# MoE tail of a two-layer transformer trunk: PSUM accumulation flags in the expert scatter, and the order of steps in the router prologue

A Trainium2 kernel in Tile, reviewed for correctness before it was run.

## The reference

~~~python
import math
import jax
import jax.numpy as jnp
from jax import lax
import numpy as np
D_MODEL = 1024
BATCH = 1
SEQ = 256
DEPTH = 2
HEAD_DIM = 64
N_HEADS_A = 8
N_KV_A = 2
HPG_A = N_HEADS_A // N_KV_A
N_HEADS_B = 8
N_HEADS = N_HEADS_A + N_HEADS_B
WIDTH_A = N_HEADS_A * HEAD_DIM
WIDTH_B = N_HEADS_B * HEAD_DIM
MIX_WIDTH = WIDTH_A + WIDTH_B
KV_A = N_KV_A * HEAD_DIM
IN_SPLITS = (WIDTH_A, KV_A, KV_A, KV_A, KV_A, KV_A, KV_A, N_HEADS_A * 3, WIDTH_B, WIDTH_B, WIDTH_B)
IN_WIDTH = sum(IN_SPLITS)
CMP_LEN = 32
CMP_STRIDE = 16
CMP_HIDDEN = 256
SEL_BLOCK = 64
SEL_TOPK = 16
WIN_A = 512
NSA_QBLOCK = 64
DIL_PAIRS = ((128, 1), (512, 4), (2048, 16))
N_BUCKETS = 32
MAX_DISTANCE = 2048
D_FF = 2816
N_EXPERTS = 8
TOP_K = 2
D_FF_EXPERT = 3584
MOE_CHUNK = 256
RMS_EPS = 1e-6
NEG = -1e30
SCALE = HEAD_DIM ** -0.5
kernel_name = 'hymba_nsa_dilated_moe_trunk'
def rmsnorm(x, g):
    xf = x.astype(jnp.float32)
    y = xf * lax.rsqrt(jnp.mean(xf * xf, axis=-1, keepdims=True) + RMS_EPS)
    return (y * g.astype(jnp.float32)).astype(x.dtype)
def t5_bucket(dist):
    dist = jnp.maximum(dist, 0)
    max_exact = N_BUCKETS // 2
    scaled = jnp.log(jnp.maximum(dist, 1).astype(jnp.float32) / max_exact) / math.log(MAX_DISTANCE / max_exact)
    large = jnp.minimum(max_exact + (scaled * (N_BUCKETS - max_exact)).astype(jnp.int32), N_BUCKETS - 1)
    return jnp.where(dist < max_exact, dist, large)
def masked_softmax(s, mask):
    p = jax.nn.softmax(jnp.where(mask, s, NEG), axis=-1)
    return jnp.where(mask, p, 0.0)
def swiglu(h, w_gate, w_up, w_down):
    return (jax.nn.silu(h @ w_gate) * (h @ w_up)) @ w_down
def compress_tokens(kv, pos_emb, w1, b1, w2):
    B, S, G, dh = kv.shape
    n_cmp = (S - CMP_LEN) // CMP_STRIDE + 1
    idx = jnp.arange(n_cmp)[:, None] * CMP_STRIDE + jnp.arange(CMP_LEN)[None, :]
    blocks = kv[:, idx] + pos_emb[:, None, :]
    flat = blocks.transpose(0, 3, 1, 2, 4).reshape(B, G, n_cmp, CMP_LEN * dh)
    return jax.nn.gelu(flat @ w1 + b1) @ w2
def nsa_mixer(q, k_c, v_c, k_s, v_s, k_w, v_w, gate_logits, q_norm, k_norm,
              cmp_pos, cmp_w1, cmp_b1, cmp_w2, tbl):
    B, S = q.shape[0], q.shape[1]
    G, H, dh, QA = N_KV_A, HPG_A, HEAD_DIM, NSA_QBLOCK
    qh = rmsnorm(q, q_norm).reshape(B, S, G, H, dh).transpose(0, 2, 3, 1, 4)
    kc = rmsnorm(compress_tokens(k_c, cmp_pos[0], cmp_w1[0], cmp_b1[0], cmp_w2[0]), k_norm[0])
    vc = compress_tokens(v_c, cmp_pos[1], cmp_w1[1], cmp_b1[1], cmp_w2[1])
    n_cmp = kc.shape[2]
    n_sb = S // SEL_BLOCK
    ks = rmsnorm(k_s, k_norm[1]).reshape(B, n_sb, SEL_BLOCK, G, dh).transpose(0, 3, 1, 2, 4)
    vs = v_s.reshape(B, n_sb, SEL_BLOCK, G, dh).transpose(0, 3, 1, 2, 4)
    pad = ((0, 0), (0, 0), (WIN_A, 0), (0, 0))
    kw = jnp.pad(rmsnorm(k_w, k_norm[2]).transpose(0, 2, 1, 3), pad)
    vw = jnp.pad(v_w.transpose(0, 2, 1, 3), pad)
    gates = jax.nn.sigmoid(gate_logits.astype(jnp.float32)).reshape(B, S, G, H, 3).transpose(0, 2, 3, 1, 4)
    tbl_g = tbl.reshape(G, H, N_BUCKETS)
    c_start = jnp.arange(n_cmp)[:, None] * CMP_STRIDE
    s_start = jnp.arange(n_sb)[None, :] * SEL_BLOCK
    overlap = jnp.clip(jnp.minimum(c_start + CMP_LEN, s_start + SEL_BLOCK) - jnp.maximum(c_start, s_start), 0, None)
    overlap = overlap.astype(jnp.float32) / CMP_LEN
    c_end = jnp.arange(n_cmp) * CMP_STRIDE + CMP_LEN - 1
    blk_j = jnp.arange(n_sb)
    k_sel = min(SEL_TOPK, n_sb)
    b_ix = jnp.arange(B)[:, None, None, None]
    g_ix = jnp.arange(G)[None, :, None, None]
    g5 = jnp.arange(G)[None, :, None, None, None]
    h5 = jnp.arange(H)[None, None, :, None, None]
    def block(i):
        t0 = i * QA
        t = t0 + jnp.arange(QA)
        qi = lax.dynamic_slice_in_dim(qh, t0, QA, axis=3)
        dist_c = t[:, None] - c_end[None, :]
        bias_c = tbl[:, t5_bucket(dist_c)].reshape(G, H, QA, n_cmp)
        s_c = jnp.einsum('bghqd,bgnd->bghqn', qi, kc).astype(jnp.float32) * SCALE + bias_c
        p_c = masked_softmax(s_c, dist_c >= 0)
        o_c = jnp.einsum('bghqn,bgnd->bghqd', p_c, vc)
        imp = jnp.einsum('bghqn,nj->bgqj', p_c, overlap)
        cur = t // SEL_BLOCK
        forced = (blk_j[None, :] == 0) | (blk_j[None, :] == cur[:, None]) | (blk_j[None, :] == cur[:, None] - 1)
        future = blk_j[None, :] * SEL_BLOCK > t[:, None]
        imp = jnp.where(forced, 1e6, jnp.where(future, -1e6, imp))
        _, sel = lax.top_k(imp, k_sel)
        k_g = ks[b_ix, g_ix, sel].reshape(B, G, QA, k_sel * SEL_BLOCK, dh)
        v_g = vs[b_ix, g_ix, sel].reshape(B, G, QA, k_sel * SEL_BLOCK, dh)
        pos = (sel[..., None] * SEL_BLOCK + jnp.arange(SEL_BLOCK)).reshape(B, G, QA, k_sel * SEL_BLOCK)
        dist_s = t[:, None] - pos
        bias_s = tbl_g[g5, h5, t5_bucket(dist_s)[:, :, None]]
        s_s = jnp.einsum('bghqd,bgqnd->bghqn', qi, k_g).astype(jnp.float32) * SCALE + bias_s
        p_s = masked_softmax(s_s, (dist_s >= 0)[:, :, None])
        o_s = jnp.einsum('bghqn,bgqnd->bghqd', p_s, v_g)
        k_wi = lax.dynamic_slice_in_dim(kw, t0, WIN_A + QA, axis=2)
        v_wi = lax.dynamic_slice_in_dim(vw, t0, WIN_A + QA, axis=2)
        pos_w = t0 - WIN_A + jnp.arange(WIN_A + QA)
        dist_w = t[:, None] - pos_w[None, :]
        mask_w = (dist_w >= 0) & (dist_w < WIN_A) & (pos_w[None, :] >= 0)
        bias_w = tbl[:, t5_bucket(dist_w)].reshape(G, H, QA, WIN_A + QA)
        s_w = jnp.einsum('bghqd,bgkd->bghqk', qi, k_wi).astype(jnp.float32) * SCALE + bias_w
        p_w = masked_softmax(s_w, mask_w)
        o_w = jnp.einsum('bghqk,bgkd->bghqd', p_w, v_wi)
        g = lax.dynamic_slice_in_dim(gates, t0, QA, axis=3)
        return g[..., 0:1] * o_c + g[..., 1:2] * o_s + g[..., 2:3] * o_w
    out = lax.map(block, jnp.arange(S // QA))
    return out.transpose(1, 0, 4, 2, 3, 5).reshape(B, S, WIDTH_A).astype(q.dtype)
def dilated_branch(q, k, v, tbl, window, dil):
    B, S, H, dh = q.shape
    L = S // dil
    band = window // dil
    nb = -(-L // band)
    Lp = nb * band
    def to_blocks(a):
        a = a.reshape(B, L, dil, H, dh).transpose(0, 2, 3, 1, 4)
        a = jnp.pad(a, ((0, 0), (0, 0), (0, 0), (0, Lp - L), (0, 0)))
        return a.reshape(B, dil, H, nb, band, dh)
    def with_prev(a):
        prev = jnp.pad(a[:, :, :, :-1], ((0, 0), (0, 0), (0, 0), (1, 0), (0, 0), (0, 0)))
        return jnp.concatenate([prev, a], axis=4)
    qb = to_blocks(q)
    kk = with_prev(to_blocks(k))
    vv = with_prev(to_blocks(v))
    a_ix = jnp.arange(band)[:, None]
    c_ix = jnp.arange(2 * band)[None, :]
    n = band + a_ix - c_ix
    key_idx = (jnp.arange(nb)[:, None, None] - 1) * band + c_ix[None]
    mask = (n >= 0) & (n <= band) & (key_idx >= 0)
    bias = tbl[:, t5_bucket(n * dil)]
    s = jnp.einsum('brhnqd,brhnkd->brhnqk', qb, kk).astype(jnp.float32) * SCALE + bias[:, None]
    s = jnp.where(mask, s, NEG)
    m = jnp.max(s, axis=-1, keepdims=True)
    e = jnp.exp(s - m)
    den = jnp.sum(e, axis=-1)
    o = jnp.einsum('brhnqk,brhnkd->brhnqd', e, vv) / den[..., None]
    lse = m[..., 0] + jnp.log(den)
    o = o.reshape(B, dil, H, Lp, dh)[:, :, :, :L].transpose(0, 3, 1, 2, 4).reshape(B, S, H, dh)
    lse = lse.reshape(B, dil, H, Lp)[..., :L].transpose(0, 3, 1, 2).reshape(B, S, H)
    return o, lse
def dilated_mixer(q, k, v, q_norm, k_norm, tbl):
    B, S = q.shape[0], q.shape[1]
    qn = rmsnorm(q, q_norm)
    kn = rmsnorm(k, k_norm)
    outs, lses = [], []
    for window, dil in DIL_PAIRS:
        o, lse = dilated_branch(qn, kn, v, tbl, window, dil)
        outs.append(o)
        lses.append(lse)
    w = jax.nn.softmax(jnp.stack(lses), axis=0)
    o = jnp.einsum('ibsh,ibshd->bshd', w, jnp.stack(outs))
    return o.reshape(B, S, WIDTH_B).astype(q.dtype)
def moe_swiglu(h, router_w, w_gate, w_up, w_down):
    B, S, D = h.shape
    hf = h.reshape(-1, D)
    N = hf.shape[0]
    NK = N * TOP_K
    logits = (hf @ router_w).astype(jnp.float32)
    top_logit, top_e = lax.top_k(logits, TOP_K)
    gate = jax.nn.softmax(top_logit, axis=-1)
    e_flat = top_e.reshape(-1)
    tok_flat = jnp.arange(NK) // TOP_K
    order = jnp.argsort(e_flat)
    e_sorted = e_flat[order]
    counts = jnp.bincount(e_flat, length=N_EXPERTS)
    padded = (counts + MOE_CHUNK - 1) // MOE_CHUNK * MOE_CHUNK
    start = jnp.cumsum(counts) - counts
    pend = jnp.cumsum(padded)
    pstart = pend - padded
    dest = pstart[e_sorted] + jnp.arange(NK) - start[e_sorted]
    n_chunks = -(-NK // MOE_CHUNK) + N_EXPERTS
    rows = n_chunks * MOE_CHUNK
    row_tok = jnp.zeros((rows,), jnp.int32).at[dest].set(tok_flat[order])
    row_gate = jnp.zeros((rows,), jnp.float32).at[dest].set(gate.reshape(-1)[order])
    chunk_e = jnp.minimum(jnp.sum(jnp.arange(n_chunks)[:, None] * MOE_CHUNK >= pend[None, :], axis=1), N_EXPERTS - 1)
    def run_chunk(args):
        tok, e = args
        return swiglu(hf[tok], w_gate[e], w_up[e], w_down[e])
    y = lax.map(run_chunk, (row_tok.reshape(n_chunks, MOE_CHUNK), chunk_e))
    out = jnp.zeros((N, D), jnp.float32).at[row_tok].add(y.reshape(rows, D).astype(jnp.float32) * row_gate[:, None])
    return out.astype(h.dtype).reshape(B, S, D)
def setup_inputs(seed: int = 0) -> dict:
    key = jax.random.key(seed)
    k = jax.random.split(key, 24)
    n_dense = (DEPTH + 1) // 2
    n_moe = DEPTH // 2
    def nrm(kk, shape, scale):
        return jax.random.normal(kk, shape, jnp.float32) * scale
    def gain(kk, shape):
        return 1.0 + 0.02 * jax.random.normal(kk, shape, jnp.float32)
    return {
        'x': nrm(k[0], (BATCH, SEQ, D_MODEL), 1.0),
        'rel_bias': nrm(k[1], (N_BUCKETS, N_HEADS), 0.5),
        'attn_norm': gain(k[2], (DEPTH, D_MODEL)),
        'w_in': nrm(k[3], (DEPTH, D_MODEL, IN_WIDTH), D_MODEL ** -0.5),
        'nsa_q_norm': gain(k[4], (DEPTH, HEAD_DIM)),
        'nsa_k_norm': gain(k[5], (DEPTH, 3, HEAD_DIM)),
        'cmp_pos': nrm(k[6], (DEPTH, 2, CMP_LEN, HEAD_DIM), 0.1),
        'cmp_w1': nrm(k[7], (DEPTH, 2, CMP_LEN * HEAD_DIM, CMP_HIDDEN), (CMP_LEN * HEAD_DIM) ** -0.5),
        'cmp_b1': nrm(k[8], (DEPTH, 2, CMP_HIDDEN), 0.01),
        'cmp_w2': nrm(k[9], (DEPTH, 2, CMP_HIDDEN, HEAD_DIM), CMP_HIDDEN ** -0.5),
        'dil_q_norm': gain(k[10], (DEPTH, HEAD_DIM)),
        'dil_k_norm': gain(k[11], (DEPTH, HEAD_DIM)),
        'out_norm': gain(k[12], (DEPTH, MIX_WIDTH)),
        'w_out': nrm(k[13], (DEPTH, MIX_WIDTH, D_MODEL), MIX_WIDTH ** -0.5),
        'ffn_norm': gain(k[14], (DEPTH, D_MODEL)),
        'ffn_w_gate': nrm(k[15], (n_dense, D_MODEL, D_FF), D_MODEL ** -0.5),
        'ffn_w_up': nrm(k[16], (n_dense, D_MODEL, D_FF), D_MODEL ** -0.5),
        'ffn_w_down': nrm(k[17], (n_dense, D_FF, D_MODEL), D_FF ** -0.5),
        'router_w': nrm(k[18], (n_moe, D_MODEL, N_EXPERTS), D_MODEL ** -0.5),
        'exp_w_gate': nrm(k[19], (n_moe, N_EXPERTS, D_MODEL, D_FF_EXPERT), D_MODEL ** -0.5),
        'exp_w_up': nrm(k[20], (n_moe, N_EXPERTS, D_MODEL, D_FF_EXPERT), D_MODEL ** -0.5),
        'exp_w_down': nrm(k[21], (n_moe, N_EXPERTS, D_FF_EXPERT, D_MODEL), D_FF_EXPERT ** -0.5),
    }
def reference(x, rel_bias, attn_norm, w_in, nsa_q_norm, nsa_k_norm, cmp_pos, cmp_w1, cmp_b1, cmp_w2,
              dil_q_norm, dil_k_norm, out_norm, w_out, ffn_norm, ffn_w_gate, ffn_w_up, ffn_w_down,
              router_w, exp_w_gate, exp_w_up, exp_w_down):
    B, S, _ = x.shape
    tbl = rel_bias.astype(jnp.float32).T
    tbl_a = tbl[:N_HEADS_A]
    tbl_b = tbl[N_HEADS_A:]
    split_points = [int(v) for v in np.cumsum(IN_SPLITS)[:-1]]
    def heads(a):
        return a.reshape(B, S, -1, HEAD_DIM)
    h = x
    for layer in range(DEPTH):
        u = rmsnorm(h, attn_norm[layer])
        proj = u @ w_in[layer]
        qa, kca, vca, ksa, vsa, kwa, vwa, ga, qb, kb, vb = jnp.split(proj, split_points, axis=-1)
        o_a = nsa_mixer(heads(qa), heads(kca), heads(vca), heads(ksa), heads(vsa), heads(kwa), heads(vwa), ga,
                        nsa_q_norm[layer], nsa_k_norm[layer], cmp_pos[layer], cmp_w1[layer], cmp_b1[layer],
                        cmp_w2[layer], tbl_a)
        o_b = dilated_mixer(heads(qb), heads(kb), heads(vb), dil_q_norm[layer], dil_k_norm[layer], tbl_b)
        o = jnp.concatenate([rmsnorm(o_a, out_norm[layer, :WIDTH_A]), rmsnorm(o_b, out_norm[layer, WIDTH_A:])], axis=-1)
        h = h + o @ w_out[layer]
        v = rmsnorm(h, ffn_norm[layer])
        if layer % 2 == 0:
            h = h + swiglu(v, ffn_w_gate[layer // 2], ffn_w_up[layer // 2], ffn_w_down[layer // 2])
        else:
            h = h + moe_swiglu(v, router_w[layer // 2], exp_w_gate[layer // 2], exp_w_up[layer // 2], exp_w_down[layer // 2])
    return h
_drawn_inputs = setup_inputs
def setup_inputs(seed=0):
    import zlib
    import numpy as np
    out = dict(_drawn_inputs(seed))
    spreads = {}
    factors = {'nsa_k_norm': 3.559, 'cmp_b1': 3.361, 'dil_q_norm': 2.712, 'dil_k_norm': 3.335}
    for name, (base, spread) in spreads.items():
        noise = np.random.default_rng([zlib.crc32(name.encode()), seed]).standard_normal(out[name].shape)
        drawn = base * np.exp(spread * noise) if base else spread * noise
        out[name] = jnp.asarray(drawn.astype(out[name].dtype))
    for name, factor in factors.items():
        out[name] = (out[name] * factor).astype(out[name].dtype)
    return out
~~~

## The kernel before

This version deadlocked:

~~~text
DeadlockException: Deadlock detected!
Tile raw_4835 (needed by I-4836, InstDMACopy from kernel.py::59) is waiting for a slot of tag 'raw' (without tag= or offset=, a tile's tag is its name) of pool 'main' (bufs=4); all of that tag's slots are held by raw_4751, raw_4753, raw_4755, raw_4757.
Tile ga_4819 (needed by I-4820, InstMatmult from kernel.py::748) is waiting for a slot of tag 'tr' of pool 'ps' (bufs=2); all of that tag's slots are held by count_4796, ga_4807.
If the tiles on a line above must be live at the same time, raise bufs= for their tag or give some of them another tag.
  line 1137, in kernel: with _tile.TileContext(nc) as tc:
~~~

Parts that the change does not touch are left out, as marked.

~~~python
import math
from contextlib import ExitStack
import numpy as np
import concourse.bass as bass
import concourse.tile as tile
from concourse import mybir
from concourse._compat import with_exitstack
F32 = mybir.dt.float32
F32R = mybir.dt.float32r
BF16 = mybir.dt.bfloat16
I32 = mybir.dt.int32
U32 = mybir.dt.uint32
AF = mybir.ActivationFunctionType
ALU = mybir.AluOpType
AX = mybir.AxisListType
PSUM = bass.MemoryType.PSUM
DRAM = bass.MemoryType.DRAM
S = 256
NT = 2
D = 1024
KD = 8
L = 2
HD = 64
DFF = 2816
KFF = DFF // 128
NE = 8
FE = 3584
EPS = 1e-6
BIG = 1e30
NCMP = 15
W_A = 1304
GELU_C = math.sqrt(2.0 / math.pi)
C_ID, C_TRI, C_IOTA, C_BDM, C_VALID, C_END = 0, 128, 256, 386, 394, 396
R_AN, R_FN, R_ON, R_POS, R_B1, R_END = 0, 16, 32, 48, 112, 120
W1_AFTER = 0
MM, TR, ACC = 3, 2, 2
COMPRESS_FIRST = False
SQ = 2
PER = 1
N_RAW, N_PART = 4, 5
DEEP = N_RAW + 5
N_HI, N_LO = 4, 3
class Weights:
# ... lines 44 to 51 left out
    def load(self, upto):
        while self.loaded < min(upto, len(self.specs)):
            src, nk, w = self.specs[self.loaded]
            if self.loaded in self.spare:
                t = self.raw_pool.tile([128, 2048], F32, name="raw", tag=self.spare[self.loaded])
            else:
                t = self.raw_pool.tile([128, 2048], F32, name="raw", tag="raw", bufs=self.n_raw)
# ... lines 59 to 75 left out
    def take(self):
# ... lines 77 to 79 left out
        for k in range(0, nk, step):
            m = min(step, nk - k)
            src = raw[:, k:k + m, :].rearrange("p k w -> p (k w)")
            hi = self.part_pool.tile([128, 1024], F32R, name="whi", tag="whi", bufs=self.n_part)
            lo = self.part_pool.tile([128, 1024], F32R, name="wlo", tag="wlo", bufs=self.n_part)
# ... lines 85 to 87 left out
class Flow:
# ... lines 89 to 93 left out
    def hi(self):
        ws = self.ws
        if ws.used < len(ws.specs):
            raw, nk, w = ws.next_raw()
            src = raw.rearrange("p k w -> p (k w)")
            hi = self.pool.tile([128, 2048], F32R, name="whi", tag="ehi", bufs=N_HI)
            ws.nc.scalar.activation(hi, src, AF.Copy)
            self.his.append((src, hi, nk, w))
    def lo(self):
        if self.his:
            src, hi, nk, w = self.his.pop(0)
            lo = self.pool.tile([128, 2048], F32R, name="wlo", tag="elo", bufs=N_LO)
# ... lines 106 to 112 left out
def trunk_kernel(ctx: ExitStack, tc: tile.TileContext, T: dict, out: bass.AP):
    nc = tc.nc
    pe, act, dve, pool, sp = nc.tensor, nc.scalar, nc.vector, nc.gpsimd, nc.sync
    const = ctx.enter_context(tc.tile_pool(name="const", bufs=1))
    main = ctx.enter_context(tc.tile_pool(name="main", bufs=1))
    ps = ctx.enter_context(tc.tile_pool(name="ps", bufs=2, space=PSUM))
    dram = ctx.enter_context(tc.tile_pool(name="dram", bufs=1, space=DRAM))
    def bank(tag, bufs, name):
        return ps.tile([128, 512], F32, name=name, tag=tag, bufs=bufs)
# ... lines 122 to 129 left out
    BANKS_A = (tr_bank,)
    BANKS_B = (tr_bank, cmp_bank)
# ... lines 132 to 136 left out
    A_CHUNKS = [(512, 512), (1024, 280), (0, 512)]
    B_CHUNKS = [(512, 512), (0, 512), (1024, 512)]
    FFN_CHUNKS = [(c, min(512, DFF - c)) for c in range(0, DFF, 512)]
    MOE_CHUNKS = [(c, 512) for c in range(0, FE, 512)]
    for l in range(L):
# ... lines 142 to 145 left out
        for i, (c0, cw) in enumerate(B_CHUNKS):
            cols(w, 0, 4, W_A + c0, cw)
            cols(w, 4, 4, W_A + c0, cw)
            if i == W1_AFTER:
                w1_at.append(len(specs))
                for q in range(2):
                    for v in range(2):
                        cols(T["cmp_w1"][l, v], q * 8, 8, 0, 256)
                        plain.add(len(specs) - 1)
        w = T["w_out"][l]
        for k0 in (0, 4):
# ... lines 157 to 166 left out
        else:
            seq = [(e, c) for e in range(NE) for c in range(len(MOE_CHUNKS))]
            first = len(specs)
            for i in range(len(seq) + 1):
                if i < len(seq):
                    e, c = seq[i]
                    for w in (T["exp_w_gate"][l // 2, e], T["exp_w_up"][l // 2, e]):
# ... lines 174 to 180 left out
    ws = Weights(nc, specs, plain, main, parts_scope.enter_context(tc.tile_pool(name="parts", bufs=1)), N_RAW, N_PART)
    later = ("x6", "x5", "x3", "x7", "x4")
    ws.spare = {i: later[(i - first) % DEEP - N_RAW] for i in range(first, len(specs)) if (i - first) % DEEP >= N_RAW}
    h = [main.tile([128, D], F32, name=f"h{t}") for t in range(NT)]
    vec0 = const.tile([R_FN, 128], F32, name="vec0")
    sp.dma_start(out=vec0, in_=T["attn_norm"].rearrange("l (k p) -> (l k) p", p=128))
    cc = const.tile([128, C_END], F32, name="cc")
# ... lines 188 to 200 left out
    def columns(vec, name):
# ... lines 202 to 204 left out
        v = const.tile([128, n], F32, name=name)
# ... lines 206 to 213 left out
    def late_constants():
        vec1 = const.tile([R_END - R_FN, 128], F32, name="vec1")
# ... lines 216 to 221 left out
        vec2 = const.tile([12, 2, HD], F32, name="vec2")
# ... lines 223 to 227 left out
        relb = const.tile([32, 16], F32, name="relb")
        pool.dma_start(out=relb, in_=T["rel_bias"])
        w2 = const.tile([128, L * 2, 2, HD], F32, name="w2")
        pool.dma_start(out=w2, in_=T["cmp_w2"].rearrange("l v (u p) d -> p (l v) u d", p=128))
        wr = const.tile([128, KD, NE], F32, name="wr")
# ... lines 233 to 235 left out
        hg = const.tile([128, 12], F32, name="hg")
        act.activation(hg, tv2[:, :12], AF.Copy)
        qg = const.tile([128, 12], F32, name="qg")
        dve.tensor_scalar(out=qg, in0=hg, scalar1=-(HD ** -0.5), scalar2=None, op0=ALU.mult)
        return hg, qg, relb, w2, wr
    ones = const.tile([128, 128], BF16, name="ones")
    dve.memset(ones, 1.0)
    before = const.tile([128, 128], BF16, name="before")
    dve.tensor_copy(before, tri)
    scr = dram.tile([16, 512], F32, name="scr")
    def bias_rows(apool):
        oh = apool.tile([32, 512], F32, name="oh", tag="ns", bufs=2)
        pool.dma_start(out=oh, in_=T["c_onehot"])
        cn = apool.tile([16, 512], F32, name="cn", tag="ns", bufs=2)
# ... lines 250 to 252 left out
        rv = apool.tile([16, 512], F32, name="rv", tag="pt", bufs=2)
        dve.scalar_tensor_tensor(out=rv, in0=b[0:16, :], scalar=-1.0, in1=cn, op0=ALU.mult, op1=ALU.add)
        sp.dma_start(out=scr, in_=rv)
    def rsqrt(ms, shape, name):
        y = main.tile(shape, F32, name=f"y_{name}", tag="rs_y_" + name, bufs=2)
        w = main.tile(shape, F32, name=f"w_{name}", tag="rs_w_" + name)
        ish = main.tile(shape, I32, name=f"i_{name}", tag="rs_i_" + name)
# ... lines 260 to 267 left out
    def mean_eps(ss, shape, n, name):
        ms = main.tile(shape, F32, name=f"ms_{name}", tag="rs_m_" + name, bufs=2)
        dve.tensor_scalar(out=ms, in0=ss, scalar1=1.0 / n, scalar2=EPS, op0=ALU.mult, op1=ALU.add)
        return ms
    def row_rstd(src, n, name):
        ss = main.tile([128, NT], F32, name="ss", tag="ss_" + name, bufs=2)
        for t in range(NT):
            junk = main.tile([128, D], BF16, name="junk", tag="junk")
# ... lines 276 to 285 left out
    def transpose_split(src, row, l, hi, lo, ks):
        for i in range(0, len(ks), 2):
            b = tr_bank("ut").rearrange("p (k t) -> p k t", k=2)
            for j in range(2):
# ... lines 290 to 317 left out
    def parts():
        hi = main.tile([128, KD, S], F32R, name="uhi", tag="uhi")
        lo = main.tile([128, KD, S], F32R, name="ulo", tag="ulo")
        return hi, lo
    def column_groups(c, fine):
        return [(0, 256), (256, 256)] if fine and c == 1 else [(0, 512)]
    def out_banks(bank, cw):
        if cw == 512:
# ... lines 326 to 338 left out
    def attention(l, apool, hi, lo, following):
        ta = [main.tile([128, 4, 384], F32, name=f"ta{g}", tag=f"x{g}") for g in range(2)]
        tb = main.tile([128, 8, 256], F32, name="tb", tag="x3")
        xp = [apool.tile([128, 16, 2, 16], F32, name=f"xp{i}", tag=f"xp{i}") for i in range(2)]
        cp = [apool.tile([128, 8, 16], F32, name=f"cp{i}") for i in range(NT)]
# ... lines 344 to 355 left out
        qv = main.tile([128, 2, NT, 512], F32, name="qv", tag="x7")
        qa, vb = qv[:, 0], qv[:, 1]
        pa = main.tile([128, NT, W_A - 512], F32, name="pa", tag="x6")
        pb = main.tile([128, NT, 1024], F32, name="pb", tag="x5")
# ... lines 360 to 366 left out
        def head_rstd(src, n, name, scale=None):
            ss = apool.tile([128, NT, n], F32, name="hss", tag="hss_" + name)
            for t in range(NT):
                sq = apool.tile([128, 512], F32, name="sq", tag="sq", bufs=SQ)
# ... lines 371 to 414 left out
        def branch(units, t, scores, vpj, tbl, banks):
            J = 128 * (t + 1)
            x0 = 128 * (1 - t)
            nj = t + 1
            def front(u, k):
                b = banks[k % len(banks)]("sc")
                ns = apool.tile([128, 512], F32, name="ns", tag="ns", bufs=2)
                mn = apool.tile([128, 4], F32, name="mn", tag="mn", bufs=3)
# ... lines 423 to 430 left out
            def back(ns, k):
# ... lines 432 to 434 left out
                pt = apool.tile([128, 512], F32, name="pt", tag="pt", bufs=2)
# ... lines 436 to 448 left out
        oa = apool.tile([128, NT, 512], F32, name="oa", tag="o")
        g3 = apool.tile([128, NT, 8, 3], F32, name="g3")
        def combine(o, den, t, br):
            r = apool.tile([128, 8], F32, name="rd", tag="rd", bufs=2)
            dve.reciprocal(out=r, in_=den)
            cf = apool.tile([128, 8], F32, name="cf", tag="cf", bufs=2)
            if br == 0 and t == 0:
                dve.scalar_tensor_tensor(out=cf, in0=r, scalar=valid, in1=g3[:, t, :, br],
                                         op0=ALU.mult, op1=ALU.mult)
# ... lines 458 to 460 left out
            if br != 1:
                dst = main.tile([128, 512], F32, name="part", tag="junk")
# ... lines 463 to 466 left out
        def compress_load():
            kv = apool.tile([128, 4, 2, HD], F32, name="kv", tag="kv")
# ... lines 469 to 473 left out
        def compress(kv):
# ... lines 475 to 496 left out
            hs = apool.tile([128, 128], F32, name="hs")
# ... lines 498 to 500 left out
            gelu = apool.tile([128, 4, 4, 32], F32, name="gelu", tag="xp0")
# ... lines 502 to 510 left out
            gr = apool.tile([128, 2, 2, 4, 16], F32, name="gr")
# ... lines 512 to 520 left out
            kc = apool.tile([32, 2, HD], F32, name="kc")
            act.activation(kc[:, 0, :], b3[0:32, 0:HD], AF.Copy, scale=0.5)
            bd = apool.tile([128, 8, HD], F32, name="bd", tag="kv")
            dve.tensor_tensor(out=bd, in0=b3[:, 64:64 + HD].unsqueeze(1).to_broadcast([128, 8, HD]),
                              in1=bdm.unsqueeze(2).to_broadcast([128, 8, HD]), op=ALU.mult)
            sq = apool.tile([32, HD], F32, name="ksq")
            ss = apool.tile([32, 1], F32, name="kss")
# ... lines 528 to 533 left out
            kct = apool.tile([128, 2, 16], F32, name="kct")
# ... lines 535 to 539 left out
        def compressed(t, qh, ql, kct, bd):
# ... lines 541 to 545 left out
            cs = apool.tile([128, 8, NCMP], F32, name="cs", tag="cs")
# ... lines 547 to 551 left out
            mn = apool.tile([128, 8], F32, name="cmn", tag="cmn")
# ... lines 553 to 555 left out
            den = apool.tile([128, 8], F32, name="cden", tag="cden")
# ... lines 557 to 559 left out
            ct = apool.tile([128, 128], F32, name="ct", tag="ct")
# ... lines 561 to 564 left out
        def group_a(dq):
            q = main.tile([128, 2, 4, S], F32R, name="qta", tag="x2")
            k = apool.tile([128, 2, 2, S], F32R, name="kta")
# ... lines 568 to 575 left out
            e3 = apool.tile([128, NT, 24], F32, name="e3")
# ... lines 577 to 579 left out
            for t in range(NT):
                J = 128 * (t + 1)
                o = [acc_bank(f"o{br}") for br in range(2)]
                den = [apool.tile([128, 8], F32, name=f"den{br}", tag="den", bufs=4) for br in range(2)]
                def scores(b, u):
                    for i in range(0, len(u), 2):
                        g, qi = divmod(u[i][0], 4)
                        p = slice(g * 64, g * 64 + 64)
# ... lines 588 to 600 left out
        def group_b(ob):
            qkt = main.tile([128, 8, S], F32, name="qktb", tag="x4")
# ... lines 603 to 605 left out
            for t in range(NT):
                J = 128 * (t + 1)
                n = 4 // (t + 1)
                o = acc_bank("o")
                den = apool.tile([128, 8], F32, name="den", tag="den", bufs=4)
# ... lines 611 to 619 left out
                rd = apool.tile([128, 8], F32, name="rd", tag="rd", bufs=2)
# ... lines 621 to 644 left out
        po = main.tile([128, 8, S], F32R, name="po", tag="uhi")
        transpose_split([oa[:, t, :] for t in range(NT)], R_ON, l, po[:, 0:4], po[:, 4:8], range(4))
        ra = row_rstd([oa[:, t, :] for t in range(NT)], 512, "oa")
        ob = apool.tile([128, NT, 512], F32, name="ob", tag="o")
        group_b(ob)
        pob = main.tile([128, 8, S], F32R, name="pob", tag="x4")
# ... lines 651 to 656 left out
    def ffn(l, hi, lo):
        rs = row_rstd(h, D, "h")
        th, tl = [[main.tile([128, 8, S], F32R, name=name, tag=f"x{x0 + i}") for i in range(3)]
# ... lines 660 to 670 left out
        for i, (c0, cw) in enumerate(FFN_CHUNKS):
            gh = main.tile([128, 2, NT, 512], F32, name="gh", tag=("x0", "x7")[i % 2])
            sg, hc = gh[:, 0], gh[:, 1]
            gb = [mm_bank("fg") for _ in range(NT)]
            dense(gb, hi, lo, cw)
            for t in range(NT):
                act.activation(sg[:, t, :cw], gb[t][:, :cw], AF.Silu, scale=rs[:, t:t + 1])
            ub = [acc_bank("fu") for _ in range(NT)]
            dense(ub, hi, lo, cw)
            for t in range(NT):
                dve.scalar_tensor_tensor(out=hc[:, t, :cw], in0=ub[t][:, :cw], scalar=rs[:, t:t + 1],
                                         in1=sg[:, t, :cw], op0=ALU.mult, op1=ALU.mult)
            turn(c0, cw, hc)
        hi, lo = parts()
        for c, bank in enumerate((mm_bank, acc_bank)):
            y = [bank("y") for _ in range(NT)]
            for k in range(KFF):
                if k % 4 == 0:
                    w = ws.take()
                for t in range(NT):
                    s = slice(t * 128, (t + 1) * 128)
                    product3(y[t], th[k // 8][:, k % 8, s], tl[k // 8][:, k % 8, s], *w[k % 4], k == 0, k == KFF - 1)
            residual(c * 512, 512, y)
            lift(R_AN, l + 1, c * 512, 512, hi, lo)
        return hi, lo
    def moe(l, mpool, lb, hg, scale_rest):
        mx = mpool.tile([128, NT, 8], F32, name="mx")
        ix = mpool.tile([128, NT, 8], U32, name="ix")
        fx = mpool.tile([128, NT, 8], F32, name="fx")
        one = [mpool.tile([128, NT, NE], F32, name=f"one{i}") for i in range(2)]
        sel = mpool.tile([128, NT, NE], BF16, name="sel")
        pos = mpool.tile([128, NT, NE], F32, name="pos")
        few = mpool.tile([128, NE], F32, name="few")
        number = mpool.tile([128, NE], I32, name="number")
        most = mpool.tile([128, 1], F32, name="most")
        flag = mpool.tile([128, 1], I32, name="flag")
        both = mpool.tile([128, 128], F32, name="both")
        gt = mpool.tile([128, 2, NT], F32, name="gt")
        gte = mpool.tile([128, NT, NE], F32, name="gte")
        acc = [mpool.tile([128, D], F32, name=f"acc{t}") for t in range(NT)]
        again = tri
        ie = iota.unsqueeze(1).to_broadcast([128, NT, NE])
        def per_expert(v):
            return v.unsqueeze(2).to_broadcast([128, NT, NE])
        ss = main.tile([128, NT], F32, name="ss", tag="ss_h", bufs=2)
        rs = main.tile([128, NT], F32, name="y_h", tag="rs_y_h", bufs=2)
        def squares():
            for t in range(NT):
                junk = main.tile([128, D], BF16, name="junk", tag="junk")
                act.activation(junk, h[t], AF.Square, accum_out=ss[:, t:t + 1])
        def rstd_steps():
            ms = main.tile([128, NT], F32, name="ms_h", tag="rs_m_h", bufs=2)
            w = main.tile([128, NT], F32, name="w_h", tag="rs_w_h")
            ish = main.tile([128, NT], I32, name="i_h", tag="rs_i_h")
            yield dve.tensor_scalar(out=ms, in0=ss, scalar1=1.0 / D, scalar2=EPS, op0=ALU.mult, op1=ALU.add)
            yield dve.tensor_single_scalar(out=ish, in_=ms.bitcast(I32), scalar=1, op=ALU.logical_shift_right)
            yield dve.tensor_scalar(out=rs.bitcast(I32), in0=ish, scalar1=-1.0, scalar2=float(0x5f3759df),
                                    op0=ALU.mult, op1=ALU.add)
            for _ in range(3):
                yield dve.tensor_tensor(out=w, in0=rs, in1=rs, op=ALU.mult)
                yield dve.scalar_tensor_tensor(out=w, in0=w, scalar=-0.5, in1=ms, op0=ALU.mult, op1=ALU.mult)
                yield dve.scalar_tensor_tensor(out=rs, in0=w, scalar=1.5, in1=rs, op0=ALU.add, op1=ALU.mult)
        def slots(e):
            so = mpool.tile([128, NT, 128], F32, name="so", tag="so", bufs=2)
            own = so[:, 0, :]
            dve.scalar_tensor_tensor(out=own, in0=again, scalar=few[:, e:e + 1], in1=slot, op0=ALU.mult, op1=ALU.add)
            for t in reversed(range(NT)):
                dve.tensor_scalar(out=so[:, t, :], in0=own, scalar1=pos[:, t, e:e + 1], scalar2=None,
                                  op0=ALU.is_equal)
            x = main.tile([128, KD, 2, 128], F32R, name="xe", tag=("ulo", "uhi")[e % 2])
            held[e] = [so, x]
        def gather(e, k):
            so, x = held[e][:2]
            b = tr_bank("ga")
            for j in range(4):
                f = slice((k + j) * 128, (k + j + 1) * 128)
                for t in range(NT):
                    pe.matmul(b[:, j * 128:(j + 1) * 128], hg[:, t, f], so[:, t, :], start=(t == 0), stop=(t == NT - 1))
            return x[:, k:k + 4], b
        def upper(x, b):
            act.activation(x[:, :, 0, :], b.rearrange("p (k t) -> p k t", k=4), AF.Copy)
        def lower(x, b):
            dve.tensor_tensor(out=x[:, :, 1, :], in0=b.rearrange("p (k t) -> p k t", k=4),
                              in1=x[:, :, 0, :].bitcast(F32), op=ALU.subtract)
        def rstd_of(e):
            so = held[e][0]
            b = tr_bank("rl")
            for t in range(NT):
                pe.matmul(b[:, 0:1], so[:, t, :], rs[:, t:t + 1], start=(t == 0), stop=(t == NT - 1))
            rl = mpool.tile([128, 1], F32, name="rl", tag="rl", bufs=2)
            dve.tensor_copy(rl, b[:, 0:1])
            held[e] += rl, pe.value_load(number[0:1, e:e + 1], min_val=0, max_val=S)
        held = {}
        def place(e):
            so = held[e][0]
            b = tr_bank("pl")
            for t in range(NT):
                pe.transpose(b[:, t * 128:(t + 1) * 128], so[:, t, :], ident)
            for t in range(NT):
                pe.matmul(b[:, 256:257], so[:, t, :], gte[:, t, e:e + 1], start=(t == 0), stop=(t == NT - 1))
            st = mpool.tile([128, S], F32R, name="st", tag="st", bufs=3)
            act.activation(st, b[:, 0:256], AF.Copy)
            gs = mpool.tile([128, 1], F32, name="gs", tag="gs", bufs=2)
            dve.tensor_copy(gs, b[:, 256:257])
            return st, gs
        def by_number(e, many, fewer):
            with tc.If(held[e][3] > 64) as cond:
                many()
            with cond.Else():
                fewer()
        HI, LO, MIX = slice(0, 128), slice(128, 256), slice(64, 192)
        def terms(e, x, mix, steps):
            x = x.rearrange("p k i t -> p k (i t)")
            def many():
                for b, k, wh, wl, first, last in steps:
                    product3(b, x[:, k, HI], x[:, k, LO], wh, wl, first, last)
            def few():
                for b, k, wh, wl, first, last in steps:
                    pe.matmul(b, x[:, k, MIX], wh, start=first, stop=False)
                    pe.matmul(b, x[:, k, MIX], wl, start=False, stop=last)
            if mix:
                by_number(e, many, few)
            else:
                many()
        def up(e, x, b, half, mix):
            terms(e, x, mix, [(b, k, wh, wl, k == 0, k == KD - 1) for k, (wh, wl) in enumerate(flow.take(), half * 4)])
        def down(e, c, ht, y, half):
            terms(e, ht, True, [(y[n], half * 2 + i, wh[:, n * 512:(n + 1) * 512], wl[:, n * 512:(n + 1) * 512],
                                 c + half + i == 0, c == len(MOE_CHUNKS) - 1 and half + i == 2)
                                for i, (wh, wl) in enumerate(flow.take()) for n in range(2)])
        def turn(e, hc):
            b = tr_bank("eT")
            def many():
                for f in range(4):
                    pe.transpose(b[:, f * 128:(f + 1) * 128], hc[:, f * 128:(f + 1) * 128], ident)
            def few():
                for f in range(4):
                    pe.matmul(b[:, f * 128:(f + 1) * 128], hc[:, f * 128:(f + 1) * 128], both, start=True, stop=True)
            by_number(e, many, few)
            return mpool.tile([128, 4, 2, 128], F32R, name="eth", tag="eth"), b
        def weigh(gs, y, yhl, lower):
            for n in range(2):
                f = slice(n * 512, (n + 1) * 512)
                if lower:
                    dve.scalar_tensor_tensor(out=yhl[:, 1, f], in0=y[n], scalar=gs, in1=yhl[:, 0, f].bitcast(F32),
                                             op0=ALU.mult, op1=ALU.subtract)
                else:
                    act.activation(yhl[:, 0, f], y[n], AF.Copy, scale=gs)
        def scatter(c, t, first, pair):
            f = slice(c * 512, (c + 1) * 512)
            b = tr_bank("scat")
            for i, (st, yhl) in enumerate(pair):
                for j in range(2):
                    pe.matmul(b, st[:, t * 128:(t + 1) * 128], yhl[:, j, f], start=(i + j == 0), stop=(i + j == 2))
            return t, f, first, b
        def gain_of(t, f, first, b):
            dve.tensor_tensor(out=acc[t][:, f], in0=(h if first else acc)[t][:, f], in1=b, op=ALU.add)
        last = len(MOE_CHUNKS) - 1
        seq = [(e, c) for e in range(NE) for c in range(len(MOE_CHUNKS))]
        left, pair = [], []
        flow = Flow(ws, mpool, DEEP)
        def router():
            rstd = rstd_steps()
            squares()
            for t in range(NT):
                dve.max(out=mx[:, t, :], in_=lb[t])
            for t in range(NT):
                dve.max_index(out=ix[:, t, :], in_max=mx[:, t, :], in_values=lb[t])
            flow.hi()
            dve.tensor_copy(fx, ix)
            for i in range(2):
                dve.tensor_tensor(out=one[i], in0=ie, in1=per_expert(fx[:, :, i]), op=ALU.is_equal)
            dve.tensor_tensor(out=sel, in0=one[0], in1=one[1], op=ALU.add)
            next(rstd)
            next(rstd)
            rb = tr_bank("rk")
            pe.matmul(rb[:, 0:NE], before, sel[:, 0, :], start=True, stop=True)
            pe.matmul(rb[:, NE:2 * NE], ones, sel[:, 0, :], start=True, stop=False)
            pe.matmul(rb[:, NE:2 * NE], before, sel[:, 1, :], start=False, stop=True)
            cb = tr_bank("count")
            for t in range(NT):
                pe.matmul(cb[:, 0:NE], ones, sel[:, t, :], start=(t == 0), stop=(t == NT - 1))
            dve.scalar_tensor_tensor(out=pos, in0=rb[:, 0:2 * NE].rearrange("p (t e) -> p t e", t=NT), scalar=1.0,
                                     in1=sel, op0=ALU.add, op1=ALU.mult)
            dve.tensor_scalar(out=few, in0=cb[:, 0:NE], scalar1=64.0, scalar2=None, op0=ALU.is_le)
            next(rstd)
            slots(0)
            x0 = gather(0, 0)
            flow.hi()
            upper(*x0)
            x1 = gather(0, 4)
            upper(*x1)
            flow.hi()
            scale_rest()
            flow.lo()
            lower(*x0)
            for _ in rstd:
                pass
            lower(*x1)
            dve.tensor_copy(number, cb[:, 0:NE])
            flow.lo()
            dve.tensor_reduce(out=most, in_=cb[:, 0:NE], axis=AX.X, op=ALU.max)
            dve.tensor_scalar(out=flag, in0=most, scalar1=-128.0, scalar2=0.0, op0=ALU.add, op1=ALU.max)
            for i in range(2):
                dve.tensor_tensor(out=both[:, i * 64:(i + 1) * 64], in0=ident[:, 0:64], in1=ident[:, 64:128],
                                  op=ALU.add)
            rstd_of(0)
            dve.tensor_tensor(out=gt[:, 1, :], in0=mx[:, :, 1], in1=mx[:, :, 0], op=ALU.subtract)
            dve.tensor_tensor(out=gt[:, 1, :], in0=gt[:, 1, :], in1=rs, op=ALU.mult)
            flow.lo()
            act.activation(gt[:, 1, :], gt[:, 1, :], AF.Exp)
            flow.hi()
        def gates():
            dve.tensor_scalar(out=gt[:, 0, :], in0=gt[:, 1, :], scalar1=1.0, scalar2=None, op0=ALU.add)
            dve.reciprocal(out=gt[:, 0, :], in_=gt[:, 0, :])
            dve.tensor_tensor(out=gt[:, 1, :], in0=gt[:, 1, :], in1=gt[:, 0, :], op=ALU.mult)
            for i in range(2):
                dve.tensor_tensor(out=one[i], in0=one[i], in1=per_expert(gt[:, i, :]), op=ALU.mult)
            dve.tensor_tensor(out=gte, in0=one[0], in1=one[1], op=ALU.add)
        with tc.manual_schedule():
            pool.memset(again[:, 0:64], 0.0)
            pool.memset(again[:, 64:128], -64.0)
            prev = None
            router()
            for step in seq + [None]:
                e, c = step or (NE, 0)
                if step:
                    _, x, rl, _ = held[e]
                    b = mm_bank("eg")
                    up(e, x, b, 0, False)
                    flow.hi()
                    flow.lo()
                    up(e, x, b, 1, False)
                    sg = mpool.tile([128, 512], F32, name="esg", tag="esg")
                    act.activation(sg, b, AF.Silu, scale=rl)
                    add = scatter(*left.pop(0)) if left else None
                    flow.hi()
                    flow.lo()
                    if add:
                        gain_of(*add)
                    b = mm_bank("eu")
                    up(e, x, b, 0, True)
                    flow.hi()
                    flow.lo()
                    up(e, x, b, 1, True)
                    dve.scalar_tensor_tensor(out=sg, in0=b, scalar=rl, in1=sg, op0=ALU.mult, op1=ALU.mult)
                    flow.hi()
                    flow.lo()
                if prev:
                    pe_, pc, ht = prev
                    if pc == 0:
                        y = [acc_bank("ey") for _ in range(2)]
                    down(pe_, pc, ht, y, 0)
                    flow.hi()
                    flow.lo()
                    final = step == seq[-1]
                    if final:
                        nxt, b = turn(e, sg)
                        upper(nxt, b)
                        lower(nxt, b)
                    g = None
                    if step and e + 1 < NE and c in (3, 4):
                        g = gather(e + 1, (c - 3) * 4)
                    down(pe_, pc, ht, y, 1)
                    if final:
                        ht = nxt
                    elif step:
                        ht, b = turn(e, sg)
                        upper(ht, b)
                    flow.hi()
                    flow.lo()
                    if step and not final:
                        lower(ht, b)
                    if g:
                        upper(*g)
                        lower(*g)
                    if pc == last:
                        st, gs = pair[-1]
                        yhl = main.tile([128, 2, D], F32R, name="yhl", tag=f"x{1 + pe_ % 2}")
                        weigh(gs, y, yhl, False)
                        weigh(gs, y, yhl, True)
                        pair[-1] = st, yhl
                        if pe_ % 2 or pe_ == NE - 2:
                            left.extend((n, t, pe_ == 1, pair) for n in range(2) for t in range(NT))
                            pair = []
                elif step:
                    ht, b = turn(e, sg)
                    upper(ht, b)
                    lower(ht, b)
                if step:
                    prev = e, c, ht
                    if (e, c) == (0, 0):
                        gates()
                    if (e, c) == (0, 2):
                        over = nc.values_load(flag[0:1, 0:1], min_val=0, max_val=128)
                    if c == 1:
                        pair.append(place(e))
                    if e + 1 < NE:
                        if c == 2:
                            slots(e + 1)
                        if c == 5:
                            rstd_of(e + 1)
            while left:
                gain_of(*scatter(*left.pop(0)))
        def store():
            for n in range(2):
                for t in range(NT):
                    f = slice(n * 512, (n + 1) * 512)
                    sp.dma_start(out=out[0, t * 128:(t + 1) * 128, f], in_=acc[t][:, f])
        store()
        with tc.If(over > 0):
            beyond(l, mpool, acc, pos, gte, rs)
            store()
    def beyond(l, mpool, acc, pos, gte, rs):
        pg = mpool.tile([128, 2, NT, NE], F32, name="pg")
        dve.tensor_scalar(out=pg[:, 0], in0=pos, scalar1=-128.0, scalar2=None, op0=ALU.add)
        dve.tensor_copy(pg[:, 1], gte)
        keep = dram.tile([128, 2 * NT, NE], F32, name="keep")
        sp.dma_start(out=keep, in_=pg.rearrange("p a t e -> p (a t) e"))
        def piece(src, nk, w):
            t = main.tile([128, 2048], F32, name="raw", tag="raw", bufs=N_RAW).rearrange("p (k w) -> p k w", w=w)
            sp.dma_start(out=t, in_=src.rearrange("e (k p) f -> p (e k) f", p=128))
            return t
        with tc.For_i(0, NE, 1) as e:
            es = bass.ds(e, 1)
            c = mpool.tile([128, 2 * NT, 1], F32, name="bc", tag="bc")
            sp.dma_start(out=c, in_=keep[:, :, es])
            so = mpool.tile([128, NT, 128], F32, name="bso", tag="so", bufs=2)
            for t in range(NT):
                dve.tensor_scalar(out=so[:, t, :], in0=slot, scalar1=c[:, t, :], scalar2=None, op0=ALU.is_equal)
            b = tr_bank("bq")
            for i in range(2):
                for t in range(NT):
                    pe.matmul(b[:, i:i + 1], so[:, t, :], c[:, NT + t, :] if i == 0 else rs[:, t:t + 1],
                              start=(t == 0), stop=(t == NT - 1))
            gs = mpool.tile([128, 2], F32, name="bgs", tag="rl", bufs=2)
            dve.tensor_copy(gs, b[:, 0:2])
            x = main.tile([128, KD, 128], F32, name="bx", tag="uhi")
            for k in range(KD):
                b = tr_bank("bg")
                f = slice(k * 128, (k + 1) * 128)
                for t in range(NT):
                    pe.matmul(b[:, 0:128], h[t][:, f], so[:, t, :], start=(t == 0), stop=(t == NT - 1))
                act.activation(x[:, k, :], b[:, 0:128], AF.Copy, scale=gain(R_FN, l, k))
            y = [acc_bank("by") for _ in range(2)]
            for n in range(len(MOE_CHUNKS)):
                f = slice(n * 512, (n + 1) * 512)
# ... lines 1018 to 1026 left out
                sg = mpool.tile([128, 512], F32, name="bsg", tag="esg")
# ... lines 1028 to 1033 left out
                ht = mpool.tile([128, 512], F32, name="bht", tag="eth")
                act.activation(ht, b, AF.Copy)
                for half in range(2):
                    r0 = n * 512 + half * 256
                    wt = piece(T["exp_w_down"][l // 2, es, r0:r0 + 256, :], 2, D)
                    for kk in range(2):
                        k = half * 2 + kk
                        for m in range(2):
                            pe.matmul(y[m], ht[:, k * 128:(k + 1) * 128], wt[:, kk, m * 512:(m + 1) * 512],
                                      start=(n + k == 0), stop=(n == len(MOE_CHUNKS) - 1 and k == 3))
            b = tr_bank("bp")
            for t in range(NT):
                pe.transpose(b[:, t * 128:(t + 1) * 128], so[:, t, :], ident)
            st = mpool.tile([128, S], F32, name="bst", tag="st", bufs=3)
            act.activation(st, b[:, 0:256], AF.Copy)
            for m in range(2):
                f = slice(m * 512, (m + 1) * 512)
                ys = mpool.tile([128, 512], F32, name="bys", tag="esg")
                act.activation(ys, y[m], AF.Copy, scale=gs[:, 0:1])
                for t in range(NT):
                    b = tr_bank("bs")
                    pe.matmul(b, st[:, t * 128:(t + 1) * 128], ys, start=True, stop=True)
                    dve.tensor_tensor(out=acc[t][:, f], in0=acc[t][:, f], in1=b, op=ALU.add)
    hi, lo = parts()
# ... lines 1058 to 1060 left out
    for l in range(L):
# ... lines 1062 to 1064 left out
        def to_moe():
            ht = main.tile([128, KD, S], F32, name="ht", tag="uhi")
            row = main.tile([128, D], F32, name="row", tag="x1")
            v = T["ffn_norm"][l]
            sp.dma_start(out=row, in_=bass.AP(tensor=v.tensor, offset=v.offset, ap=[[0, 128], [1, D]]))
            rows_g = main.tile([128, NT, D], F32, name="hg_rows", tag="x0")
            wg = const.tile([128, KD, NE], F32, name="wg")
# ... lines 1072 to 1085 left out
        with tc.tile_pool(name=f"attn{l}", bufs=1) as apool:
# ... lines 1087 to 1091 left out
        else:
            parts_scope.close()
            with tc.tile_pool(name=f"moe{l}", bufs=1) as mpool:
# ... lines 1095 to 1114 left out
_INS = ['x', 'rel_bias', 'attn_norm', 'w_in', 'nsa_q_norm', 'nsa_k_norm', 'cmp_pos', 'cmp_w1', 'cmp_b1', 'cmp_w2',
        'dil_q_norm', 'dil_k_norm', 'out_norm', 'w_out', 'ffn_norm', 'ffn_w_gate', 'ffn_w_up', 'ffn_w_down',
        'router_w', 'exp_w_gate', 'exp_w_up', 'exp_w_down']
_OUTS = [((1, S, D), 'float32')]
def kernel(**inputs):
# ... lines 1120 to 1128 left out
    for name, a in values.items():
        a = _np.ascontiguousarray(a)
        arrays[f"in_{name}_dram"] = a
        args[name] = nc.dram_tensor(f"in_{name}_dram", a.shape, _mybir.dt.from_np(a.dtype), kind="ExternalInput").ap()
    outs = []
    for i, (shape, dtype) in enumerate(_OUTS):
        dt = _mybir.dt.from_np(_np.dtype(dtype))
        outs.append(nc.dram_tensor(f"out_{i}_dram", shape, dt, kind="ExternalOutput").ap())
    with _tile.TileContext(nc) as tc:
        trunk_kernel(tc, args, outs[0])
    r = _run(nc, [arrays], core_ids=[0])
    got = tuple(r.results[0][f"out_{i}_dram"] for i in range(len(_OUTS)))
    return got[0]
~~~

## The change

The scatter adds expert outputs back to the token rows. Experts 0 to 5 go in pairs and experts 6 and 7 go alone, so the end of each accumulation group now follows the length of the pair. The router prologue now finishes the gain-scaled rows before the second half of expert 0 is gathered from them. Weight conversion, gathers and router arithmetic stay interleaved, so that the engines enter the expert loop with several weight tiles ready.

~~~diff
--- before.py
+++ after.py
@@ -820,9 +820,9 @@
             f = slice(c * 512, (c + 1) * 512)
             b = tr_bank("scat")
             for i, (st, yhl) in enumerate(pair):
                 for j in range(2):
-                    pe.matmul(b, st[:, t * 128:(t + 1) * 128], yhl[:, j, f], start=(i + j == 0), stop=(i + j == 2))
+                    pe.matmul(b, st[:, t * 128:(t + 1) * 128], yhl[:, j, f], start=(i + j == 0), stop=(i + 1 == len(pair) and j == 1))
             return t, f, first, b
         def gain_of(t, f, first, b):
             dve.tensor_tensor(out=acc[t][:, f], in0=(h if first else acc)[t][:, f], in1=b, op=ALU.add)
         last = len(MOE_CHUNKS) - 1
@@ -857,12 +857,12 @@
             slots(0)
             x0 = gather(0, 0)
             flow.hi()
             upper(*x0)
+            scale_rest()
             x1 = gather(0, 4)
             upper(*x1)
             flow.hi()
-            scale_rest()
             flow.lo()
             lower(*x0)
             for _ in rstd:
                 pass
~~~

## The check

The check is the build for the chip, then a run in the instruction-level simulator with its race detector on. The run must end, and the outputs must be finite and agree with the reference within bounds. The ways it can end:

A. it passes
B. a data race: two accesses to the same memory (SBUF, PSUM or DRAM) that nothing orders, a PSUM bank conflict among them
C. a semaphore race: a wait that different increments can meet, or an increment or clear that is not ordered with a wait and can change what the wait sees
D. deadlock or hang: instructions wait on each other for ever, whether the build finds the cycle, the simulator stops, or the run times out
E. NaN or inf turns up in an output or on the way
F. wrong values: finite, but they differ from the reference by more than the check allows
G. a read of memory that was never written or still holds another tile's data, or an access out of bounds
H. the build refuses the kernel: no space, an operand or instruction that the hardware rules do not allow, or a check of the builder such as low-precision accumulation
I. the chip stops the program with an error

## The review, before the run

**Where the old cycle was.** The ids in the deadlock report fit the source. `count_4796` and `ga_4807` hold both `tr` banks, and `ga_4819` is the bank of `gather(0, 4)`. Its eight matmuls, `upper(*x1)` and a `flow.hi()` run to id 4830. Two `scale_rest` instructions fit 4831 and 4832, and `flow.lo()` fits 4833 and 4834. The stuck load, `raw_4835` with I-4836, comes next.

A later DMA is reported as waiting beside an earlier matmul, so order is kept per engine, not globally. `lower(*x0)` is on DVE and frees `ga_4807`. For it and the first `flow.lo()` both to be stuck, DVE must be stopped at `scale_rest`.

The body of `scale_rest` is not shown. Its name, its two instructions and the `hg` argument point to it writing columns 512 to 1023 of `hg`. `gather(0, 4)` reads exactly those columns. In the old order the write had to wait for that read, the read waited for a bank, and the bank waited for DVE.

**New order, engine by engine.**
- DVE: `slots(0)`, `scale_rest` (no pending reader of that half), lo 1, `lower(*x0)`, nine rstd steps, `lower(*x1)`, `number`, lo 2, `most`.
- ACT: hi 1, hi 2, `upper(*x0)`, `upper(*x1)`, hi 3.
- PE: rk, count, `gather(0, 0)`, `gather(0, 4)`, then `rstd_of(0)`.

`rk` is freed by `pos`, and `ga` 0 takes its bank. `lower(*x0)` needs only `upper(*x0)`, so that bank is freed and `ga` 1 takes it. `upper(*x1)` and `lower(*x1)` follow. The copy to `number` and the reduction to `most` free `count`. No edge points backwards. The second gather now also reads `hg` after it is scaled.

**Conversion queues.** The router makes four hi tiles (`N_HI` 4) and three lo tiles (`N_LO` 3). Lo 1, 2 and 3 need hi 1, 2 and 3, all earlier on ACT. Lo 1 frees the first `raw` slot, so the stuck load moves. A full loop step has six takes and six `flow.hi`/`flow.lo` pairs; the first step has four of each. Each refill comes after the take that frees its slot.

**Scatter flags.** For a pair of two, `stop` is true only at i=1, j=1, and `start` only at i=0, j=0, as before. For a single expert, `stop` is now true at i=0, j=1. The old test `i + j == 2` was never true there. The Trainium skill's PSUM page says the last-matmul flag has no observable effect on hardware, so sums cannot change and the group is now properly closed. The list `pair` is complete before `left.extend(...)`, and `pair = []` rebinds rather than mutates, so `len(pair)` is stable.

**Other reuse.**
- `yhl` alternates x1 and x2. x1 previously held `row`, whose last reader is presumably `scale_rest`. The four scatters run in steps c=1 to 4, before the tag returns.
- `st` has three buffers. The fourth `place` comes after the oldest pair's scatters.
- `so`, `rl` and `gs` have two buffers, and each old tile is finished one expert earlier.
- At c=3 and 4, `tr` is taken by scat, ga and eT in turn. `gain_of` frees scat before eT, and both lowers free the rest.
- `ey` is freed by `weigh` before the next expert's c=0 output.
- The first write to `acc` uses `h` for all four (n, t), because the (0, 1) pair carries `first`.

**Least trusted place.** In the `final` branch, `upper(nxt, b)` writes tag `eth`, which has one buffer, while `down(pe_, pc, ht, y, 1)` still has to read the old tile. ACT waits there, but PE needs only weights already converted, so PE finishes and frees the slot. This holds if the `If` blocks occupy PE alone. Their register comes from `pe.value_load`, which supports that. The hidden body of `scale_rest` is the other unknown.

**Numerics, space, races.** The arithmetic is unchanged apart from the source of the second gather. No tile is added, and Tile orders both moved accesses.

Chances: A 0.77, B 0.03, C 0.01, D 0.09, E 0.01, F 0.04, G 0.02, H 0.02, I 0.01.

Forecast: A

## The result

The version passed the check.

## Why

**The earlier build and the cycle.** In code order the old router ran `x0 = gather(0, 0)`, `flow.hi()`, `upper(*x0)`, `x1 = gather(0, 4)`, `upper(*x1)`, `flow.hi()`, `scale_rest()`, `flow.lo()`, `lower(*x0)`. The `tr` tag has two slots. `rk` and `count` are written first. `pos` is the last reader of `rk`, so the first gather takes that slot.

The ids count out. `ga_4807` is followed by eight matmuls, a hi tile and its copy, and `upper(*x0)`, which reaches `ga_4819`, the second gather. Eight matmuls, `upper(*x1)`, a hi tile and its copy end at 4830. Four ids remain before `raw_4835`; two fit `scale_rest` and two the first `flow.lo()`, though part of each body is not shown.

The holders come first in code: `count_4796`, then `ga_4807`. The waiter `ga_4819` follows. Both holders have their last readers on DVE further down: `lower(*x0)` for `ga_4807`, and the reduction into `most` for `count_4796`. Both stand after `scale_rest()`. The second report line fits the same stop: `raw_4835` waits for slots that the first `flow.lo()` would begin to free, and that call also stands after `scale_rest()`.

What held DVE is an inference, since the body of `scale_rest` is among the lines left out. The likely edge is a write into the half of `hg` that `gather(0, 4)` reads. That write must wait for the read, the read for a bank, and the bank for DVE.

**Why the new order holds.** `scale_rest()` now stands before `x1 = gather(0, 4)`, so no earlier read by the second gather can hold it. DVE goes on to `flow.lo()` and `lower(*x0)`. The latter needs only `upper(*x0)`, which ACT reaches without the second gather. `ga_4807`'s slot is then released. On the same reading the gather now takes scaled rows, as a read after a write that Tile orders.

Two neighbouring repairs look weaker, and neither was run. Moving only `lower(*x0)` above the second gather, or giving `tr` a third bank if PSUM has one to spare, could give the second gather a bank. If `scale_rest` scales those columns, the gather would still read them too early.

**The scatter flag.** For a pair, `start` is true only at i=0, j=0, and `stop` only at i=1, j=1, as before. For experts 6 and 7, which go alone, `i + j` reaches only 1, so the old test `i + j == 2` never closed the group. The new test closes it at j=1. The Trainium skill's PSUM page says the last-matmul flag has no observable effect on hardware, so on a chip the sums do not depend on it. Testing `j == 1` alone would close a pair's group after two of its four matmuls.

**Single-buffer reuse at the end.** In the `final` branch the holder of `eth` is the old `ht`, written in the previous step. The waiter is `upper(nxt, b)`, and it stands before the old tile's last read in `down(pe_, pc, ht, y, 1)`. ACT waits while PE continues, because that call's weights were converted earlier. The pass shows that this closes.

**Not settled.** Both edits were applied together, so no run shows either alone. The report names only `raw` and `tr` tiles of the prologue. That points to the reorder as the cure, and it does not show whether the old flag would have failed a later check. The pass does not show whether the inputs enter the body of `with tc.If(over > 0):`.

## On a chip

The code chooses paths from token counts (`held[e][3] > 64`, `over > 0`), so the run's values vouch only for the paths that the check's inputs took. The Trainium skill's ScalarE page gives a measured table error in `exp` of up to 165 ULP for inputs in [1, 2); nothing shown says how closely the simulator follows that in the gates, or how fast the kernel runs.

## The review in hindsight

The forecast was right. The deciding step was counting ids from `ga_4819` to `raw_4835`, which placed the stopped DVE stream at `scale_rest`: "For it and the first `flow.lo()` both to be stuck, DVE must be stopped at `scale_rest`." With the blocker placed, the review went on to argue that the moved call has no pending reader in front of it and that each `tr` bank's readers can run without waiting for that bank's next user.

The word "must" is a little strong. The ids fix the position, but the engine and operands of `scale_rest` were inferred from its name, its two ids and the `hg` argument. The review says as much two sentences later and lists the call again as an unknown.

The least trusted place was the one-buffer `eth` tile in the `final` branch. It has the shape of the old fault, a new tile requested before the old one's last read, and the review closed it correctly by arguing, on the condition that the `If` blocks occupy PE alone, that the remaining reader is on PE and needs nothing from the waiting ACT.

## What to carry to other kernels

When a deadlock report names two full tags, find the last reader of each holder in code order and see what stands before those readers on the same engine. A common blocker there can explain both lines. Before raising `bufs`, check whether the blocked work is also in the wrong data order, since an extra slot can remove the wait and leave the order. When an accumulation loop has a variable number of terms, derive `stop` from its length and work it out for the shortest case.
